# A change to a kernel

A Trainium2 kernel in raw Bass. Each change is traced through the code before it is run; then its result is given, and at the end why.

## The inputs

From the reference program:

~~~python
D_MODEL = 1024
BATCH = 1
SEQ = 256
DEPTH = 2
CHUNK = 64
Q_BLOCK = 128
N_MIXERS = 2
N_RET_LAYERS = (DEPTH + 1) // 2
N_DIFF_LAYERS = DEPTH // 2
MIX_WIDTH = D_MODEL
MEM_LEN = 256
MEM_HEADS = 4
MEM_HEAD_DIM = 64
MEM_WIDTH = MEM_HEADS * MEM_HEAD_DIM
MAIN_WIDTH = MIX_WIDTH - MEM_WIDTH
RET_HEADS = 6
RET_V_DIM = MAIN_WIDTH // RET_HEADS
RET_QK_DIM = RET_V_DIM // 2
DIFF_HEADS = 6
DIFF_HEAD_DIM = MAIN_WIDTH // (2 * DIFF_HEADS)
DIFF_V_DIM = 2 * DIFF_HEAD_DIM
IN_WIDTH = 3 * MAIN_WIDTH + MEM_WIDTH
FFN_DIM = -(-8 * D_MODEL // (3 * 256)) * 256
EPS = 1e-6
DEPTH_2 = 1
HEAD_DIM = 64
SSD_HEADS = 16
SSD_GROUPS = 2
SSD_STATE = 128
SSD_CONV = 4
SSD_CHUNK = 128
SSD_WIDTH = SSD_HEADS * HEAD_DIM
SSD_BC_WIDTH = SSD_GROUPS * SSD_STATE
SSD_XBC_WIDTH = SSD_WIDTH + 2 * SSD_BC_WIDTH
FOX_HEADS = 16
FOX_WIDTH = FOX_HEADS * HEAD_DIM
MIX_WIDTH_2 = SSD_WIDTH + FOX_WIDTH
D_FF = 2816
FFN_CONV = 3
NORM_EPS = 1e-6
Z_END = SSD_WIDTH
XBC_END = Z_END + SSD_XBC_WIDTH
def setup_inputs(seed=0):
    out = dict(first_inputs(seed))
    for name, value in second_inputs(seed + 1).items():
        if name != "x":
            out[name + "_2"] = value
    return out
def setup_inputs(seed=0):
    import zlib
    import numpy as np
    out = dict(_drawn_inputs(seed))
    spreads = {}
    factors = {'mem_norm_w': 8.0,
     'mem_q_norm_w': 8.0,
     'mem_k_norm_w': 8.0,
     'ret_gn_w': 3.983,
     'diff_q_norm_w': 5.045,
     'diff_k_norm_w': 5.384,
     'diff_lambda_q2': 8.0,
     'diff_subln_w': 5.259,
     'norm_mix_w_2': 4.131,
     'ssd_conv_b_2': 14.709,
     'ssd_norm_w_2': 24.561,
     'fox_q_norm_w_2': 22.566,
     'fox_k_norm_w_2': 8.0,
     'norm_ffn_w_2': 5.796,
     'ffn_conv_b_2': 6.099,
     'ssd_d_2': 64.0}
    for name, (base, spread) in spreads.items():
        noise = np.random.default_rng([zlib.crc32(name.encode()), seed]).standard_normal(out[name].shape)
        drawn = base * np.exp(spread * noise) if base else spread * noise
        out[name] = jnp.asarray(drawn.astype(out[name].dtype))
    for name, factor in factors.items():
        out[name] = (out[name] * factor).astype(out[name].dtype)
    return out
~~~

## The kernel

This version passes the check below. Parts that the changes do not touch are left out, as marked.

~~~python
import math
from contextlib import ExitStack
import numpy as np
import concourse.bass as bass
from concourse import mybir
P = 128
T = 256
DM = 1024
KT = DM // P
FF = 2816
FT = FF // P
RING = 4
AHEAD = 3
EPS = 1e-6
MASKED = 1e30
LAMBDA_INIT = 0.8 - 0.6 * math.exp(-0.3)
# ... lines 17 to 40 left out
CCOL, _at = {}, 0
for _n, _w in CONSTS:
    CCOL[_n] = _at
    _at += _w
NCONST = _at
def constants():
    c = np.zeros((P, NCONST), np.float32)
    def put(name, a):
        c[:, CCOL[name]:CCOL[name] + a.shape[1]] = a
# ... lines 50 to 57 left out
    put("causal", causal)
    put("means64", np.tile(np.kron(np.eye(2), np.full((64, 1), 1 / 64)), 16))
    put("means128", np.full((P, 32), 1 / 128))
    spread = np.zeros((32, P))
    for half in range(2):
        spread[half, 64 * half:64 * half + 64] = -1
        spread[2 + half, 64 * half:64 * half + 64] = 1
# ... lines 65 to 71 stand in the diff
        self.name, self.n, self.blocks, self.ring0, self.out0 = name, n, blocks, ring0, out0
        self.per = len(blocks)
        self.group = 8 // n if name[:2] == "ob" else 1
        self.outs = n // self.per * self.group
        self.banks = 2 if name[:2] in ("in", "oa") else 4
        self.body, self.turns = body, n // body
        self.inputs = OUT_INPUTS.get(name, list(range(sum(blocks))))
    def tile(self, i, c):
        g = self.ring0 + c
        return g % RING, g + self.body * i
# ... lines 82 to 101 left out
        before = self.out0 - 1
        return (before if before % 2 == b else before - 1) + 1
def phases():
    at, out, all_, widths = 0, 0, {}, []
    for name, n, blocks, body in PHASES:
        p = all_[name] = Phase(name, n, blocks, body, at, out)
        at, out = at + n, out + p.outs
        widths += [b * P for b in blocks] * (n // p.per)
    return all_, widths
def plans():
    plan = {0: [[] for _ in range(28)], 1: [[] for _ in range(28)], 2: [[] for _ in range(61)]}
    def at(layer, slot, kind, *key):
        plan[layer][slot].append((kind, *key))
    def norm(layer, slot, tile, soon=False):
        at(layer, slot, "squares", tile)
        at(layer, slot + 1, "norm", tile)
        plan[layer][slot + 2].insert(0, ("spread", tile))
        if soon:
            at(layer, slot + 2, "norm_soon", tile)
        else:
            plan[layer][slot + 3].insert(0, ("norm_out", tile))
    def unit(layer, slot, kind, h, maps=1):
# ... lines 124 to 129 left out
    def mem_pairs(layer):
        for pair in range(2):
# ... lines 132 to 134 left out
            for n in range(2):
                at(layer, slot + 1, "softmax", "mem", 2 * pair + n, 0)
                at(layer, slot + 1 + n, "weights", "mem", 2 * pair + n)
# ... lines 138 to 143 stand in the diff
    norm(0, 2, 18)
    norm(0, 4, 24)
    mem_pairs(0)
    for n, slot in enumerate((5, 6, 9, 10, 13, 14)):
        at(0, slot, "turn", 6 + n)
    for j, slot in enumerate((10, 12, 14)):
        at(0, slot + 1, "ret_out", 2 * j)
        at(0, slot + 2, "ret_out", 2 * j + 1)
        at(0, slot, "ret_scores", 2 * j)
        at(0, slot, "ret_scores", 2 * j + 1)
    for k in (6, 7):
        at(0, 11, "mix", k)
# ... lines 156 to 165 stand in the diff
        norm(1, slot, t)
    norm(1, 16, 6 + 64, True)
    norm(1, 23, 10 + 64, True)
# ... lines 169 to 171 left out
    for n, slot in enumerate((11, 12, 17, 18, 19, 20)):
# ... lines 173 to 175 left out
        first, soft, turned, last = slots
# ... lines 177 to 180 left out
    for h, slot in enumerate((9, 11, 13, 15, 18, 20)):
        for m in range(2):
            at(1, slot, "scores", "diff", h, m)
    for k, slot in ((6, 11), (7, 11), (0, 19), (1, 19), (2, 23), (3, 23), (4, 26), (5, 26)):
# ... lines 185 to 188 left out
    for s, slot in enumerate((13, 14, 14, 15, 15)):
# ... lines 190 to 213 left out
    for g, slot in ((0, 28), (1, 40)):
# ... lines 215 to 219 left out
def program(nc, x_in, mem_in, params_in, consts_in, w, out):
# ... lines 221 to 223 left out
    PH, WIDTH = phases()
    PLAN = plans()
    NRING = len(WIDTH)
    MUL, ADD, SUB = ALU.mult, ALU.add, ALU.subtract
    ds = bass.ds
    with ExitStack() as ctx:
        def sb(name, cols, dt=f32):
            return ctx.enter_context(nc.sbuf_tensor(name, [P, cols], dt))
# ... lines 232 to 236 left out
        act_hi = sb("act_hi", FT * T, f32r)
# ... lines 238 to 241 left out
        u = sb("u", 44 * T)
        v_tok = sb("v_tok", 2 * DM)
        x_tok = sb("x_tok", 2 * DM)
        par = sb("par", NPARAM)
        con = sb("con", NCONST)
        scratch = sb("scratch", 4 * T)
        sq = scratch[:, 0:2 * T]
# ... lines 249 to 255 stand in the diff
        rstd = sb("rstd", T)
        halo = con[:, CCOL["dist"]:CCOL["dist"] + 2 * 264]
        negmax, rowsum, rrow = sb("negmax", 4), sb("rowsum", 4), sb("rrow", 4)
        lam = sb("lam", 8)
        tmp = sb("tmp", 3072)
        roots_b = sb("roots_b", 512)
        spread_r = sb("spread_r", 4 * P, f32r)
        root_hi, root_parts = sb("root_hi", P, f32r), sb("root_parts", P, f32r)
        bank = [ctx.enter_context(nc.psum_tensor(f"bank{b}", [P, 512], f32)) for b in range(8)]
# ... lines 265 to 286 left out
        tile_done = sem("tile_done")
# ... lines 288 to 294 left out
        sq_done, ss_done = sem("sq_done"), sem("ss_done")
        xh_done, xl_done = sem("xh_done"), sem("xl_done")
        ms_done, ln_done, root_done = sem("ms_done"), sem("ln_done"), sem("root_done")
# ... lines 298 to 303 left out
        np_sq, np_ms, np_ln, np_rt, np_nt, np_out = (sem(f"norm_{s}") for s in ("sq", "ms", "ln", "rt", "nt", "out"))
# ... lines 305 to 313 left out
        lam_in, lam_ps, lam_e, lam_done = sem("lam_in"), sem("lam_ps"), sem("lam_e"), sem("lam_done")
        small_zero = sem("small_zero")
        dve_small, act_small, pe_small = sem("dve_small"), sem("act_small"), sem("pe_small")
# ... lines 317 to 325 left out
        def tile(buf, k, width=T):
            return buf[:, ds(k * T, width)]
        def two(buf, h):
            return buf[:, h * T:(h + 1) * T]
        def pcol(name, k=0, rows=P):
            return par[0:rows, ds(k + PCOL[name], 1)]
        def cmat(name, width=P):
            return con[:, CCOL[name]:CCOL[name] + width]
        def eps(which, rows=P):
# ... lines 335 to 341 left out
        NORMS = [("mem", "kv", act_hi, act_lo), ("attn0", "in0", xw_hi, xw_lo), ("ffn0", "up0", xw_hi, xw_lo),
# ... lines 343 to 346 left out
        SPEC = {(0, 20): ("means64", 1.0, 0, "memk0", 0), (0, 24): ("means64", 1.0, 0, "memk1", 0),
# ... lines 348 to 363 left out
        SLOPE = [2.0 ** (-8.0 * (h + 1) / DIFF_HEADS) for h in range(DIFF_HEADS)]
# ... lines 365 to 372 left out
        for layer in range(3):
# ... lines 374 to 396 left out
        def arrived(eng, layer, t):
# ... lines 398 to 406 left out
            else:
                order = ORDER[f"in{layer}"]
                last = order.index(t)
                eng.wait_ge(out_ready, PH[f"in{layer}"].out0 + last + 1)
        def mixed_tile(eng, layer, k):
# ... lines 412 to 417 left out
            if layer == 2 and k < 8:
                eng.wait_ge(np_out, number["norm", ("group_norm", 2, k // 4)] + 1)
# ... lines 420 to 423 left out
            elif layer == 2:
                eng.wait_ge(fx_out, k - 8 + 1)
# ... lines 426 to 431 stand in the diff
                unit_head[n_] = number["weights", key_[:3]]
                unit_ends[n_] = key_[1] != "diff" or key_[3] == 1
        @block.sync
        def _(sp):
            def load(ph, i, c, body):
                slot = (ph.ring0 + c) % RING
                g = ph.ring0 + c + body * i
# ... lines 439 to 454 left out
            sp.dma_start(ring_raw[:, 0:half], w["kv"][ds(0, P), 0:half]).then_inc(half_loaded, 16)
            sp.dma_start(ring_raw[:, half:DM], w["kv"][ds(0, P), half:DM]).then_inc(w_loaded[0], 16)
# ... lines 457 to 461 left out
            sp.dma_start(con[:, 0:early], consts_in[:, 0:early]).then_inc(ones_loaded, 16)
# ... lines 463 to 467 left out
            sp.dma_start(con[:, early:NCONST], consts_in[:, early:NCONST]).then_inc(con_loaded, 16)
            load_kv(6)
            load_kv(7)
            for name, n, _, _ in PHASES:
                ph = PH[name]
                body = 12 if ph.per == 3 else 4
# ... lines 474 to 489 left out
        def _(pe):
            mm = nc.tensor.matmul
            def project(ph, i, c, hi, lo, ready):
# ... lines 493 to 517 left out
                last.then_inc(tile_done, 1)
            def project_group(layer):
                ph = PH[f"ob{layer}"]
                ks = DM // P // ph.group
                for c in range(ph.n):
                    slot, g = ph.tile(0, c)
                    pe.wait_ge(lo_done, g + 1)
                    for j in range(ph.group):
# ... lines 526 to 529 left out
                        for k in range(ks):
# ... lines 531 to 536 left out
                            mm(b, w_hi, tile(act_lo, t), start=False, stop=False)
                            last = mm(b, w_lo, tile(act_hi, t), start=False, stop=k == ks - 1)
                        if j < ph.group - 1:
                            last.then_inc(ob_done, 1)
                        else:
                            last.then_inc(tile_done, 1)
            def mean_square(q):
# ... lines 544 to 555 stand in the diff
                if ph.turns > 1:
                    with pe.Fori(1, ph.turns) as i:
                        for c in range(ph.body):
                            project(ph, i, c, hi, lo, ready)
            def stream_ready(q):
                return lambda k: pe.wait_ge(xl_done, KT * q + k + 1)
# ... lines 562 to 566 left out
            def bank4_free():
                if issued["norm"]:
                    pe.wait_ge(np_out, issued["norm"])
# ... lines 570 to 576 left out
            def norm(layer, t):
# ... lines 578 to 585 left out
                if (layer, t) == (2, 20):
                    pe.wait_ge(act_small, 7)
# ... lines 588 to 599 left out
            def group_norm(layer, g):
                pe.wait_ge(gs_sum, 4 * g + 4)
                bank4_free()
                mm(bank[4][:, 0:T], cmat("ones512"), gsum, start=True, stop=True).then_inc(np_ms, 1)
# ... lines 604 to 618 left out
            def ret_scores(layer, h):
# ... lines 620 to 642 left out
            def scores(layer, kind, h, m):
# ... lines 644 to 662 left out
            def fox_scores(layer, p):
                q0, k0 = 20 + p, 28 + p
                pe.wait_ge(dve_small, 9)
                pe.wait_ge(np_out, norm_of(2, k0) + 1)
                pe.wait_ge(np_out, norm_of(2, q0) + 1)
                if p:
                    pe.wait_ge(fx_pt, 2 * p)
# ... lines 670 to 677 stand in the diff
                        mm(bank[2 + n][:, a:a + width], u[r0:r0 + 64, q0 * T + it * P:q0 * T + (it + 1) * P],
                           u[r0:r0 + 64, k0 * T:k0 * T + width], start=False, stop=False)
                for n in range(2):
                    mm(diagonals(bank[2 + n]), ident_r[:, :], both(mask_r), start=False, stop=True).then_inc(fx_s, 1)
            def fox_weights(layer, p):
# ... lines 683 to 698 left out
            def weights(layer, kind, h):
# ... lines 700 to 705 left out
                blocks_ = [0, 2, 1, 3] if kind == "mem" else [0, 1, 2]
# ... lines 707 to 709 left out
            def values(layer, kind, h):
# ... lines 711 to 713 left out
                    return
                f = number["fill", (layer, t)]
# ... lines 716 to 721 stand in the diff
                    values_causal(o, tok(v_tok, h * P, P, 0), tok(v_tok, h * P, P, 1), p, sm_o)
                    return
                pe.wait_ge(tr_out, number["turn", (0, (22 if layer == 0 else 26) + h // 2)] + 1)
                for tt in range(2):
                    for half in range(2):
                        c0 = (0 if layer == 0 else 2 * P) + (h - 1 + half) * 64
                        last = mm(o[64 * half:64 * half + 64, 0:T], tok(x_tok, c0, 64, tt),
# ... lines 729 to 737 left out
            def small_steps(layer, s):
# ... lines 739 to 741 left out
                pe.wait_ge(dve_small, 7)
# ... lines 743 to 748 left out
            def ssd_decay(layer, h):
                pe.wait_ge(dve_small, 9)
                if h == 0:
                    pe.wait_ge(rstd_done, 6)
# ... lines 753 to 760 stand in the diff
                if p == 0:
                    pe.wait_ge(cb_done, 2)
                bank5_free()
                issued["pair"] = p + 1
                for tt, (q, width) in enumerate(((0, T), (P, P))):
                    for n in range(2):
# ... lines 767 to 773 stand in the diff
            def follow(layer, slot0):
                def then(c):
                    for kind, *key in PLAN[layer][slot0 + c]:
                        if kind in DO:
                            DO[kind](layer, *key)
                return then
# ... lines 780 to 790 stand in the diff
                project_group(layer)
                run(f"up{layer}", xw_hi, xw_lo, stream_ready(q + 1), q + 1)
                run(f"down{layer}", act_hi, act_lo, ffn_ready(layer))
        @block.scalar
        def _(act):
            A = nc.scalar.activation
            def ln_and_exp():
                nc.scalar.preload_act_table_set("natural_log_exp_and_others")
            def split_hi(ph, i, c):
                g0 = ph.ring0 + c + AHEAD
                slot, use, g = g0 % RING, g0 // RING + (ph.body // RING) * i, g0 + ph.body * i
                known = type(i) is int
                if known:
                    if g >= NRING:
                        return
                    use = g // RING
                    slot = g % RING
                width = WIDTH[g] if known else DM
                act.wait_ge(w_loaded[slot], 16 * (use + 1))
                if not (known and g < RING):
                    act.wait_ge(tile_done, g - RING + 1)
                A(ring_hi[:, slot * DM:slot * DM + width], ring_raw[:, slot * DM:slot * DM + width],
                  ACT.Copy).then_inc(hi_done, 1)
            def stream_hi(q, m, src):
                name, _, hi, _ = NORMS[q]
                A(tile(hi, m), tile(src, m), ACT.Copy, scale=pcol(name, m)).then_inc(xh_done, 1)
            def stream_square(q, m, src):
                r = KT * q + m
                if r >= 2:
                    act.wait_ge(ss_done, r - 1)
                A(two(sq, r % 2), tile(src, m), ACT.Square).then_inc(sq_done, 1)
            def stream(q, m, src):
                if q == 6 and m == 0:
                    act.wait_ge(mix_lo, so_far["mix"])
                stream_hi(q, m, src)
                stream_square(q, m, src)
            def inverse_root(q):
                act.wait_ge(ms_done, q + 1)
                A(logs, bank[7][:, 0:T], ACT.Ln, bias=eps(0)).then_inc(ln_done, 1)
                act.wait_ge(ln_done, q + 1)
                if q:
                    act.wait_ge(out_ready, PH[NORMS[q][1]].out0)
                A(rstd[:, :], logs, ACT.Exp, scale=-0.5).then_inc(root_done, 1)
            def run(name, after=None, q=None, unrolled=False, end=None):
                ph = PH[name]
# ... lines 836 to 842 stand in the diff
                            after(ph, i, c)
                if peeled < ph.turns:
                    with act.Fori(peeled, ph.turns) as i:
                        for c in range(ph.body):
                            split_hi(ph, i, c)
# ... lines 848 to 866 left out
            def ffn_split(p, h, f):
                act.wait_ge(prod_done, p + 1)
                A(tile(act_hi, f), two(prod, h), ACT.Copy).then_inc(ffn_hi, 1)
            def silu_gate(p, h, src):
                if not (type(p) is int and p < 2):
                    act.wait_ge(prod_done, p - 1)
                A(two(gate_s, h), src, ACT.Silu).then_inc(silu_done, 1)
# ... lines 874 to 883 left out
            def last_tap(n, taps, j, n_conv, b):
# ... lines 885 to 888 left out
                A(two(tap_a, b), halo[:, b * 264 + 4:b * 264 + 260], ACT.Identity,
                  scale=pcol(wname, j * taps + taps - 1), bias=pcol(bname, j)).then_inc(conv_a, 1)
# ... lines 891 to 922 left out
            def norm(layer, t):
                _, scale, e, _, _ = SPEC[layer, t]
# ... lines 925 to 934 left out
            def decays(layer, h):
                act.wait_ge(con_loaded, 16)
                A(u[:, DECAY + h * 384:DECAY + (h + 1) * 384], cmat("distT", 384), ACT.Exp, scale=LG[h]).then_inc(r_dec, 1)
            def slopes(layer, h):
                act.wait_ge(r_pt, RET_HEADS)
                A(u[:, DECAY + h * 384:DECAY + (h + 1) * 384], cmat("dist", 384), ACT.Copy,
                  scale=SLOPE[h]).then_inc(sloped, 1)
            def ret_out(layer, h):
                act.wait_ge(r_o, h + 1)
                A(tile(u, 37 + h), bank[6][:, 0:T], ACT.Copy).then_inc(r_out, 1)
            def gate_silu(layer, n):
                arrived(act, 0, 13 + 2 * n)
                a = (12 + 2 * n) * T
                A(u[:, a:a + 2 * T], u[:, a:a + 2 * T], ACT.Silu).then_inc(r_gate, 1)
                if n == 2:
                    ln_and_exp()
            def scores(layer, kind, h, m):
# ... lines 952 to 957 left out
                for it, (a, width) in enumerate([(0, T), (T, T)] if kind == "mem" else [(0, P), (P, T)]):
                    c = 2 * (n % 2) + it
                    last = A(p[:, a:a + width], src[:, a:a + width], ACT.Exp, bias=negmax[:, c:c + 1],
                             scale=1.0 if kind == "mem" else -1.0, accum_out=rowsum[:, c:c + 1])
                last.then_inc(sm_e, 1)
            def weights(layer, kind, h):
# ... lines 964 to 968 left out
                A(probs_t(hd)[:, 0:width], bank[5][:, 0:width], ACT.Copy).then_inc(sm_pt, 1)
            def mix(layer, k):
                t = mixed_tile(act, layer, k)
                A(tile(act_hi, k), tile(u, t), ACT.Copy).then_inc(mix_hi, 1)
            def c_times_b(layer, _):
                act.wait_ge(cb_ps, 2)
                for g in range(2):
                    A(cb[:, g * 384:(g + 1) * 384], bank[4 + g][:, 0:384], ACT.Copy).then_inc(cb_done, 1)
            def small_steps(layer, s):
                z, neg = small[:, 0:T], small[:, T:2 * T]
                if s == 1:
                    act.wait_ge(dve_small, 2)
                    A(neg, neg, ACT.Exp).then_inc(act_small, 1)
                    act.wait_ge(act_small, 1)
                    A(neg, neg, ACT.Ln, bias=eps(3, 80)).then_inc(act_small, 1)
# ... lines 984 to 991 stand in the diff
                    A(tok_dt, bank[4][:, 32:64], ACT.Copy).then_inc(act_small, 1)
            def ssd_decay(layer, h):
                act.wait_ge(ss_bc, h + 1)
                if h == 0:
                    act.wait_ge(act_small, 7)
# ... lines 997 to 1002 left out
            def fox_scores(layer, p):
# ... lines 1004 to 1010 left out
            def fox_weights(layer, p):
                for n in range(2):
# ... lines 1013 to 1015 left out
                    A(fox_pt(n), bank[2 + n][:, 0:384], ACT.Copy).then_inc(fx_pt, 1)
            def exact_copies():
                act.wait_ge(con_loaded, 16)
                for dst, name, width in ((ident_r, "ident", P), (mask_r, "causal", P), (pick_r, "pick", 32)):
                    A(dst[:, :], cmat(name, width), ACT.Copy).then_inc(exact, 1)
                for d in range(4):
                    A(spread_r[:, d * P:(d + 1) * P], cmat("spread"), ACT.Copy,
                      scale=con[:, CCOL["groups"] + d:CCOL["groups"] + d + 1]).then_inc(exact, 1)
            def silu_z(layer, _):
# ... lines 1025 to 1030 stand in the diff
                    act.wait_ge(gs_sum, t)
                if t == 4:
                    act.wait_ge(np_ms, number["norm", ("group_norm", 2, 0)] + 1)
                A(gsq if t % 4 else gsum, tile(u, 8 + t), ACT.Square).then_inc(gs_sq, 1)
# ... lines 1035 to 1041 stand in the diff
                        before(c)
                    for kind, *key in PLAN[layer][slot0 + c]:
                        if kind in DO:
                            DO[kind](layer, *key)
# ... lines 1046 to 1051 left out
            for half, loaded, done in ((0, half_loaded, first_hi), (1, w_loaded[0], hi_done)):
                act.wait_ge(loaded, 16)
                a = half * DM // 2
                A(ring_hi[:, a:a + DM // 2], ring_raw[:, a:a + DM // 2], ACT.Copy).then_inc(done, 1)
# ... lines 1056 to 1080 stand in the diff
                if layer < 2:
                    run(f"up{layer}", swiglu(layer), q + 1)
                    ln_and_exp()
                    run(f"down{layer}", into_stream(q + 2), unrolled=True)
            run("up2", conv_swiglu, 6, end=lambda: ffn_split(3 * FT - 1, 1, FT - 1))
            run("down2", None, unrolled=True)
        @block.gpsimd
        def _(pool):
# ... lines 1089 to 1094 stand in the diff
                        pool.wait_ge(ms_done, q)
                    G.tensor_copy(sqsum, two(sq, r % 2)).then_inc(ss_done, 1)
                else:
                    pool.wait_ge(ss_done, r)
                    G.tensor_tensor(sqsum, sqsum, two(sq, r % 2), ADD).then_inc(ss_done, 1)
            def lo(p, h, f):
                pool.wait_ge(ffn_hi, p + 1)
                G.tensor_tensor(tile(act_lo, f), two(prod, h), tile(act_hi, f).bitcast(f32), SUB).then_inc(ffn_lo, 1)
# ... lines 1103 to 1106 left out
            def conv_ffn():
                def product(i, h):
# ... lines 1109 to 1113 left out
                    G.tensor_tensor(two(prod, h), conv_out[:, T:2 * T], two(gate_s, h), MUL).then_inc(prod_done, 1)
# ... lines 1115 to 1120 left out
            def mix(layer, k):
                pool.wait_ge(mix_hi, number["mix", (layer, k)] + 1)
                G.tensor_tensor(tile(act_lo, k), tile(u, mixed_tile(None, layer, k)),
                                tile(act_hi, k).bitcast(f32), SUB).then_inc(mix_lo, 1)
            def ssd_square(layer, t):
                pool.wait_ge(gs_sq, t + 1)
                if t % 4 == 0:
                    pool.nop().then_inc(gs_sum, 1)
# ... lines 1129 to 1150 left out
        def _(dve):
            V = nc.vector
            def split_lo(ph, i, c):
                g0 = ph.ring0 + c + AHEAD
                slot, g = g0 % RING, g0 + ph.body * i
                known = type(i) is int
                if known:
                    if g >= NRING:
                        return
                    slot = g % RING
                width = WIDTH[g] if known else DM
                dve.wait_ge(hi_done, g + 1)
                a, b = slot * DM, slot * DM + width
                V.tensor_tensor(ring_lo[:, a:b], ring_raw[:, a:b], ring_hi[:, a:b].bitcast(f32), SUB).then_inc(lo_done, 1)
            def stream_lo(q, m, src):
                name, _, hi, lo = NORMS[q]
                dve.wait_ge(xh_done, KT * q + m + 1)
                V.scalar_tensor_tensor(tile(lo, m), tile(src, m), pcol(name, m), tile(hi, m).bitcast(f32),
                                       MUL, SUB).then_inc(xl_done, 1)
            def refine(q):
                dve.wait_ge(root_done, q + 1)
                v = bank[7][:, 0:T]
                V.scalar_tensor_tensor(v, v, eps(0), rstd[:, :], ADD, MUL).then_inc(newton, 1)
                dve.wait_ge(newton, 2 * q + 1)
                V.tensor_tensor(v, v, rstd[:, :], MUL).then_inc(newton, 1)
                dve.wait_ge(newton, 2 * q + 2)
                V.scalar_tensor_tensor(rstd[:, :], v, -3.0, rstd[:, :], ADD, MUL).then_inc(rstd_done, 1)
                dve.wait_ge(rstd_done, q + 1)
            def run(name, evac, after=None, q=None, unrolled=False, before=None, before_split=None, end=None):
                ph = PH[name]
                peeled = ph.turns if unrolled else 1
                def step(i, c):
# ... lines 1183 to 1189 stand in the diff
                        dve.wait_ge(tile_done, ph.tile(i, c)[1] + 1)
                        evac(ph, i, c, bank[ph.bank(i, c)][:, 0:T])
                    if before_split:
                        before_split(ph, i, c)
                    if name != "kv":
                        split_lo(ph, i, c)
# ... lines 1196 to 1206 left out
            def kv_evac(ph, i, c, ps):
                V.tensor_tensor(tile(u, 20 + ph.out(i, c) - ph.out0), ps, rstd[:, :], MUL).then_inc(out_ready, 1)
# ... lines 1209 to 1216 left out
            def group_into_stream(layer, q):
                ph = PH[f"ob{layer}"]
                for c in range(ph.n):
                    for j in range(ph.group):
                        m = ph.group * c + j
                        if j < ph.group - 1:
                            dve.wait_ge(ob_done, sum(PH[f"ob{l}"].outs - PH[f"ob{l}"].n for l in range(layer))
                                        + (ph.group - 1) * c + j + 1)
                        else:
                            dve.wait_ge(tile_done, ph.tile(0, c)[1] + 1)
# ... lines 1227 to 1304 left out
            def norm(layer, t):
# ... lines 1306 to 1316 left out
            def norm_out(layer, t):
                _, scale, _, name, k = SPEC[layer, t]
# ... lines 1319 to 1328 left out
            def group_out(layer, g):
# ... lines 1330 to 1338 left out
            def ret_scores(layer, h):
# ... lines 1340 to 1345 left out
            def gated(layer, n):
# ... lines 1347 to 1351 left out
            def scores(layer, kind, h, m):
# ... lines 1353 to 1376 left out
            def softmax(layer, kind, h, m):
# ... lines 1378 to 1391 left out
                elif m == 1:
# ... lines 1393 to 1396 left out
                    for it, (a, width) in enumerate([(0, P), (P, T)]):
                        last = V.scalar_tensor_tensor(p[:, a:a + width], first[:, a:a + width],
                                                      rrow[:, c0 + it:c0 + it + 1], p[:, a:a + width], MUL, ADD)
                    last.then_inc(sm_n, 1)
            def values(layer, kind, h):
                t, full = filled(layer, kind, h)
                if full:
                    dve.wait_ge(sm_o, number["weights", (layer, kind, h)] + 1)
# ... lines 1405 to 1410 stand in the diff
                    dve.wait_ge(dve_small, 1)
                    V.scalar_tensor_tensor(neg, z, -1.0, z, MUL, ALU.min).then_inc(dve_small, 1)
                if s == 2:
                    dve.wait_ge(act_small, 3)
                    dve.wait_ge(small_zero, 2)
                    V.scalar_tensor_tensor(dt[0:16], z[0:16], 0.0, neg[0:16], ALU.max, ADD).then_inc(dve_small, 1)
                    V.scalar_tensor_tensor(lg[64:80], z[64:80], 0.0, neg[64:80], ALU.min, SUB).then_inc(dve_small, 1)
                    dve.wait_ge(dve_small, 4)
                    V.tensor_scalar(lg[0:16], dt[0:16], lam[0:16, 5:6], -1.0, MUL, MUL).then_inc(dve_small, 1)
                    V.memset(neg, 1.0).then_inc(dve_small, 1)
                    dve.wait_ge(dve_small, 6)
# ... lines 1422 to 1430 stand in the diff
                    dve.wait_ge(cb_done, 2)
                dve.wait_ge(ss_e, h + 1)
# ... lines 1433 to 1438 left out
            def ssd_skip(layer, t):
                dve.wait_ge(ss_y, t + 1)
                y = tile(u, 8 + t)
                V.scalar_tensor_tensor(y, y, pcol("skip", t), bank[5][:, 0:T], MUL, ADD).then_inc(ss_s, 1)
            def fox_scores(layer, p):
# ... lines 1444 to 1461 left out
            def ssd_gate(layer, t):
                dve.wait_ge(ss_s, t + 1)
# ... lines 1464 to 1470 stand in the diff
            def follow(layer, slot0, kinds):
                def steps(ph, i, c):
                    for kind, *key in PLAN[layer][slot0 + c]:
                        if kind in kinds:
# ... lines 1475 to 1483 stand in the diff
            dve.wait_ge(weights_loaded, 16)
            V.tensor_scalar(residual, residual, -0.5, None, MUL).then_inc(weighted, 1)
            dve.wait_ge(weighted, 1)
            for m in range(2):
                stream_lo(0, m, u)
            for half, hi, done in ((0, first_hi, first_lo), (1, hi_done, lo_done)):
                dve.wait_ge(hi, 1)
                a = half * DM // 2
                V.tensor_tensor(ring_lo[:, a:a + DM // 2], ring_raw[:, a:a + DM // 2],
                                ring_hi[:, a:a + DM // 2].bitcast(f32), SUB).then_inc(done, 1)
            for m in range(2, KT):
                stream_lo(0, m, u)
            for g in range(1, AHEAD):
                split_lo(PH["kv"], 0, g - AHEAD)
            dve.wait_ge(par_loaded, 16)
            for name, width, s_ in carried:
                cols = par[:, PCOL[name]:PCOL[name] + width]
# ... lines 1501 to 1509 stand in the diff
                last = V.tensor_tensor(lam[0:64, s:s + 1], par[0:64, lc + 2 * s:lc + 2 * s + 1],
                                       par[0:64, lc + 2 * s + 1:lc + 2 * s + 2], MUL)
            last.then_inc(lam_in, 1)
            dve.wait_ge(con_loaded, 16)
            for layer in range(3):
                q = LAST_Q[layer]
                if layer == 1:
                    dve.wait_ge(lam_e, 1)
# ... lines 1518 to 1523 stand in the diff
                    if layer == 2:
                        ssd_conv(ph, i, c)
                    follow(layer, 0, MIDDLE)(ph, i, c)
                n_in = PH[f"in{layer}"].n
# ... lines 1528 to 1542 left out
def kernel(**inputs):
# ... lines 1544 to 1547 left out
    w["kv"] = np.concatenate([column_tiles(a["w_mem_kv"][l]) for l in range(2)])
    def interleaved(m, n):
        return column_tiles(m).reshape(2, n, P, -1).transpose(1, 0, 2, 3).reshape(2 * n * P, -1)
    def rows(m, name):
# ... lines 1552 to 1571 left out
    def put(name, v):
        par[0:v.shape[0], PCOL[name]:PCOL[name] + v.shape[1]] = v
# ... lines 1574 to 1600 left out
    put("eps", np.tile(np.array([[EPS, 64 * EPS, EPS / (1 - LAMBDA_INIT) ** 2, 1.0]], np.float32), (P, 1)))
# ... lines 1602 to 1614 left out
~~~

## The check

Each version is built for the chip and then run in the instruction-level simulator with its race detector on. The run must end, and the outputs must be finite and agree with the reference within bounds. A version can fail by a data race, a semaphore race, a deadlock, NaN or inf, wrong values, a read of memory that it has not written, or a refusal by the build. The simulator fills memory that was never written with NaN and refuses most reads of bytes that still belong to an earlier tile.

## Change 1, to the kernel above

~~~diff
--- before.py
+++ after.py
@@ -65,7 +65,7 @@
     put("spread", np.tile(spread, (4, 1)))
     low = np.isin(np.arange(P) % 32, (2, 3))[:, None]
     put("groups", np.concatenate([np.kron(np.eye(4), np.ones((32, 1))), low], 1))
-    put("pick", np.kron(np.eye(2), np.tile(np.eye(32)[:, :16], (2, 1))))
+    put("pick", np.kron(np.diag([1, -1]), np.tile(np.eye(32)[:, :16], (2, 1))))
     return c
 class Phase:
     def __init__(self, name, n, blocks, body, ring0, out0):
@@ -138,6 +138,7 @@
                 at(layer, slot, "scores", "mem", 2 * pair + n, 0)
     for n, t in enumerate((22, 23, 26, 27)):
         at(0, n, "turn", t)
+    at(0, 1, "lam", 0)
     for h in range(RET_HEADS):
         at(0, h, "decays", h)
     norm(0, 0, 20)
@@ -156,10 +157,10 @@
     norm(0, 13, 37)
     norm(0, 15, 39)
     norm(0, 17, 41)
+    for half_, slot, kind in ((0, 18, "gated"), (1, 19, "gated_soon"), (2, 20, "gated")):
+        at(0, 20 if half_ == 2 else 18, "gate_silu", half_)
+        at(0, slot, kind, half_)
     for half_, slot in ((0, 19), (1, 19), (2, 20)):
-        at(0, slot, "gate_silu", half_)
-    for half_, slot in ((0, 19), (1, 19), (2, 20)):
-        at(0, slot, "gated", half_)
         at(0, slot, "mix", 2 * half_)
         at(0, slot, "mix", 2 * half_ + 1)
     for t, slot in ((18, 2), (0, 3), (6, 5), (2, 7), (8, 9), (4, 13), (10, 15), (8 + 64, 20)):
@@ -249,7 +250,7 @@
         sqsum = scratch[:, 2 * T:3 * T]
         logs = scratch[:, 3 * T:4 * T]
         small = scratch[0:80, :]
-        small_r = sb("small_r", T, f32r)
+        small_r = act_hi[:, 20 * T:22 * T]
         ident_r, mask_r, pick_r = sb("ident_r", P, f32r), sb("mask_r", P, f32r), sb("pick_r", 32, f32r)
         gsum, gsq = sqsum, logs
         cb = u[:, 16 * T:19 * T]
@@ -426,6 +427,14 @@
             else:
                 eng.wait_ge(sm_out, number["fill", (layer, t)] + 1)
             return t
+        def split_steps(ph, i, c):
+            if ph.name != "kv":
+                return [(i, c)]
+            s = ph.body * i + c
+            return [divmod(t, ph.body) for t in ([0, 1] if s == 0 else [s + 1]) if t < ph.n]
+        def x_steps(i, c):
+            s = 4 * i + c - 1
+            return (2 * s, 2 * s + 1) if 0 <= s < KT // 2 else ()
         unit_head, unit_ends = {}, {}
         for (name_, key_), n_ in number.items():
             if name_ == "scores":
@@ -544,12 +553,19 @@
                 if q == 0:
                     pe.wait_ge(ones_loaded, 16)
                 pe.wait_ge(ss_done, KT * (q + 1))
+                if q == 0:
+                    mm(bank[7][:, 0:T], cmat("ones1024"), sqsum, start=True, stop=False)
+                    pe.wait_ge(sq_done, KT)
+                    for r in (KT - 2, KT - 1):
+                        last = mm(bank[7][:, 0:T], cmat("ones1024"), two(sq, r % 2), start=False, stop=r == KT - 1)
+                    last.then_inc(ms_done, 1)
+                    return
                 mm(bank[7][:, 0:T], cmat("ones1024"), sqsum, start=True, stop=True).then_inc(ms_done, 1)
             def run(name, hi, lo, ready, q=None, then=None):
                 ph = PH[name]
                 for c in range(ph.body):
                     project(ph, 0, c, hi, lo, ready)
-                    if c == (1 if name == "kv" else 0) and q is not None:
+                    if c == (2 if name == "kv" else 0) and q is not None:
                         mean_square(q)
                     if then:
                         then(c)
@@ -670,8 +686,7 @@
                 blocks_ = [(0, 0, P), (1, P, T)]
                 for n in range(2):
                     pick = pick_r[:, 16 + 2 * p + n:17 + 2 * p + n].to_broadcast([P, P])
-                    for it, a, width in blocks_:
-                        mm(bank[2 + n][:, a:a + width], pick, small_r[:, 0:width], start=it == 0, stop=False)
+                    mm(bank[2 + n][:, 0:T + P], pick, small_r[:, 0:T + P], start=True, stop=False)
                 for it, a, width in blocks_:
                     for n in range(2):
                         r0 = 64 * n
@@ -716,6 +731,8 @@
                 pe.wait_ge(sm_pt, hd + 1)
                 if f:
                     pe.wait_ge(sm_out, f)
+                else:
+                    pe.wait_ge(lam_e, 1)
                 o, p = bank[6], probs_t(hd)
                 if kind == "diff":
                     pe.wait_ge(tr_out, number["turn", (1, 12 + h)] + 1)
@@ -753,8 +770,7 @@
                 else:
                     pe.wait_ge(ss_e, h)
                 pick = pick_r[:, h:h + 1].to_broadcast([P, P])
-                mm(bank[7][:, 0:T], pick, small_r[:, 0:T], start=True, stop=False)
-                mm(bank[7][:, T:T + P], pick, small_r[:, P:T], start=False, stop=False)
+                mm(bank[7][:, 0:T + P], pick, small_r[:, P:2 * T], start=True, stop=False)
                 mm(diagonals(bank[7]), mask_r[:, :], both(ident_r), start=False, stop=True).then_inc(ss_bc, 1)
             def ssd_out(layer, p):
                 pe.wait_ge(ss_p, 2 * p + 2)
@@ -767,7 +783,12 @@
                         last = mm(bank[5][64 * n:64 * n + 64, q:T], tok(x_tok, (2 * p + n) * 64, 64, tt),
                                   ssd_w(n)[:, tt * T:tt * T + width], start=tt == 0, stop=tt == 1)
                 last.then_inc(ss_y, 1)
+            def lam_sums(layer, _):
+                pe.wait_ge(lam_in, 1)
+                mm(bank[6][:, 0:2], con[0:64, CCOL["ones1024"]:CCOL["ones1024"] + P], lam[0:64, 0:2],
+                   start=True, stop=True).then_inc(lam_ps, 1)
             DO = {"norm": norm, "spread": spread, "group_norm": group_norm, "turn": turn, "ret_scores": ret_scores, "ret_out": ret_out,
+                  "lam": lam_sums,
                   "scores": scores, "weights": weights, "values": values, "cb": c_times_b, "small": small_steps,
                   "ssd_decay": ssd_decay, "ssd_out": ssd_out, "fox_scores": fox_scores,
                   "fox_weights": fox_weights, "fox_values": fox_values}
@@ -780,11 +801,6 @@
             run("kv", act_hi, act_lo, stream_ready(0), 0)
             for layer in range(3):
                 q = LAST_Q[layer]
-                if layer == 1:
-                    pe.wait_ge(lam_in, 1)
-                    mm(bank[5][:, 0:2], con[0:64, CCOL["ones1024"]:CCOL["ones1024"] + P], lam[0:64, 0:2],
-                       start=True, stop=True).then_inc(lam_ps, 1)
-                    pe.wait_ge(lam_e, 1)
                 n_in = PH[f"in{layer}"].n
                 run(f"in{layer}", xw_hi, xw_lo, stream_ready(q), q, follow(layer, 0))
                 run(f"oa{layer}", act_hi, act_lo, mixed_ready(layer), None, follow(layer, n_in))
@@ -836,7 +852,8 @@
                 peeled = ph.turns if unrolled else 1
                 for i in range(peeled):
                     for c in range(ph.body):
-                        split_hi(ph, i, c)
+                        for j, d in split_steps(ph, i, c):
+                            split_hi(ph, j, d)
                         if c == 0 and i == 0 and q is not None:
                             inverse_root(q)
                         if after:
@@ -984,8 +1001,10 @@
                     A(lam[0:16, 5:6], pcol("a_log", 0, 16), ACT.Exp).then_inc(act_small, 1)
                 if s == 3:
                     act.wait_ge(dve_small, 7)
-                    A(small_r[0:16, :], z[0:16], ACT.Copy).then_inc(act_small, 1)
-                    A(small_r[64:80, :], z[64:80], ACT.Copy, scale=-1.0).then_inc(act_small, 1)
+                    for rows in (0, 64):
+                        A(small_r[rows:rows + 16, :].rearrange("p (t d c) -> p t d c", t=2, d=2),
+                          z[rows:rows + 16].rearrange("p (t c) -> p t c", t=2).unsqueeze(2).to_broadcast([16, 2, 2, P]),
+                          ACT.Copy).then_inc(act_small, 1)
                 if s == 4:
                     act.wait_ge(pe_small, 1)
                     A(tok_neg, bank[4][:, 0:32], ACT.Copy, scale=-1.0).then_inc(act_small, 1)
@@ -1025,6 +1044,9 @@
                 arrived(act, 2, 7)
                 A(u[:, 0:8 * T], u[:, 0:8 * T], ACT.Silu).then_inc(z_silu, 1)
                 ln_and_exp()
+            def lam_exp(layer, _):
+                act.wait_ge(lam_ps, 1)
+                A(lam[:, 2:4], bank[6][:, 0:2], ACT.Exp, scale=1024.0).then_inc(lam_e, 1)
             def ssd_square(layer, t):
                 act.wait_ge(ss_g, t + 1)
                 if t:
@@ -1035,7 +1057,7 @@
             DO = {"squares": squares, "norm": norm, "group_norm": group_norm, "turn": turn, "decays": decays, "slopes": slopes,
                   "ret_out": ret_out, "gate_silu": gate_silu, "scores": scores, "weights": weights, "mix": mix,
                   "cb": c_times_b, "small": small_steps, "ssd_decay": ssd_decay, "z_silu": silu_z,
-                  "ssd_square": ssd_square, "fox_scores": fox_scores, "fox_weights": fox_weights}
+                  "ssd_square": ssd_square, "fox_scores": fox_scores, "fox_weights": fox_weights, "lam": lam_exp}
             def follow(layer, slot0, before=None):
                 def after(ph, i, c):
                     if before:
@@ -1056,25 +1078,19 @@
             for m in range(2, KT):
                 act.wait_ge(mem_loaded[m // 2], 16)
                 stream_hi(0, m, u)
-                if m >= 6:
-                    stream_square(0, m - 6, u)
             for g in range(1, AHEAD):
                 split_hi(PH["kv"], 0, g - AHEAD)
-                for m in range(3 * g - 1, 3 * g + 2):
+                for m in range(4 * g - 4, 4 * g):
                     stream_square(0, m, u)
             act.wait_ge(par_loaded, 16)
             def kv_after(ph, i, c):
-                if i == 0:
+                for m in x_steps(i, c):
                     act.wait_ge(x_loaded, 16)
-                    for m in (2 * c, 2 * c + 1):
-                        stream(1, m, x)
+                    stream(1, m, x)
             run("kv", kv_after, 0, unrolled=True)
             exact_copies()
             for layer in range(3):
                 q = LAST_Q[layer]
-                if layer == 1:
-                    act.wait_ge(lam_ps, 1)
-                    A(lam[:, 2:4], bank[5][:, 0:2], ACT.Exp, scale=1024.0).then_inc(lam_e, 1)
                 run(f"in{layer}", follow(layer, 0, ssd_conv if layer == 2 else None), q)
                 run(f"oa{layer}", follow(layer, PH[f"in{layer}"].n))
                 group_into_stream(layer, q + 1)
@@ -1089,6 +1105,10 @@
             G = nc.gpsimd
             def squares(q, m):
                 r = KT * q + m
+                if q == 0 and m >= KT - 2:
+                    pool.wait_ge(ss_done, r)
+                    pool.nop().then_inc(ss_done, 1)
+                    return
                 pool.wait_ge(sq_done, r + 1)
                 if m == 0:
                     if q:
@@ -1183,7 +1203,8 @@
                     if before:
                         before(ph, i, c)
                     if name == "kv":
-                        split_lo(ph, i, c)
+                        for j, d in split_steps(ph, i, c):
+                            split_lo(ph, j, d)
                     if c % ph.per == ph.per - 1:
                         if type(i) is int and i == 0 and c == 0 and q is not None:
                             refine(q)
@@ -1405,6 +1426,10 @@
                     V.tensor_copy(tile(u, t), bank[6][:, 0:T]).then_inc(sm_out, 1)
             def small_steps(layer, s):
                 z, neg, dt, lg = (small[:, k * T:(k + 1) * T] for k in range(4))
+                def doubled(m):
+                    return m.rearrange("p (t c) -> p t c", t=2).unsqueeze(2).to_broadcast([16, 2, 2, P])
+                def blocks4(m):
+                    return m.rearrange("p (t d c) -> p t d c", t=2, d=2)
                 if s == 0:
                     dve.wait_ge(out_ready, PH["in2"].out0 + 13)
                     V.tensor_scalar(z, z, pcol("small_b", 0, 80), None, ADD).then_inc(dve_small, 1)
@@ -1422,9 +1447,10 @@
                     V.tensor_tensor_scan(z, neg, lg, 0.0, MUL, ADD).then_inc(dve_small, 1)
                 if s == 3:
                     dve.wait_ge(act_small, 5)
-                    V.tensor_tensor(small_r[32:48, :], z[0:16], small_r[0:16, :].bitcast(f32), SUB).then_inc(dve_small, 1)
-                    V.scalar_tensor_tensor(small_r[96:112, :], z[64:80], -1.0, small_r[64:80, :].bitcast(f32),
-                                           MUL, SUB).then_inc(dve_small, 1)
+                    V.tensor_tensor(blocks4(small_r[32:48, :]), doubled(z[0:16]), blocks4(small_r[0:16, :].bitcast(f32)),
+                                    SUB).then_inc(dve_small, 1)
+                    V.tensor_tensor(blocks4(small_r[96:112, :]), doubled(z[64:80]), blocks4(small_r[64:80, :].bitcast(f32)),
+                                    SUB).then_inc(dve_small, 1)
             def ssd_weights(layer, h):
                 s = ssd_w(h)
                 if h == 0:
@@ -1464,7 +1490,7 @@
                 dve.wait_ge(z_silu, 1)
                 y = tile(u, 8 + t)
                 V.tensor_tensor(y, y, tile(u, t), MUL).then_inc(ss_g, 1)
-            DO = {"norm": norm, "norm_out": norm_out, "norm_soon": norm_out, "group_out": group_out, "ret_scores": ret_scores, "gated": gated, "scores": scores,
+            DO = {"norm": norm, "norm_out": norm_out, "norm_soon": norm_out, "group_out": group_out, "ret_scores": ret_scores, "gated": gated, "gated_soon": gated, "scores": scores,
                   "softmax": softmax, "values": values, "small": small_steps, "ssd_weights": ssd_weights,
                   "ssd_skip": ssd_skip, "ssd_gate": ssd_gate, "fox_scores": fox_scores, "fox_probs": fox_probs,
                   "fox_values": fox_values}
@@ -1475,9 +1501,8 @@
                             DO[kind](layer, *key)
                 return steps
             EARLY = {"norm_out", "softmax", "ssd_weights", "ssd_skip", "fox_probs"}
-            MIDDLE = {"group_out"}
+            MIDDLE = {"group_out", "gated_soon"}
             LATE = set(DO) - EARLY - MIDDLE
-            V.memset(small_r[:, :].bitcast(f32), 0.0).then_inc(small_zero, 1)
             carried = [("memq0", 2, 64.0), ("memk0", 2, 1.0), ("gn", 6, 1.0), ("diffq", 1, -64.0), ("diffk", 1, 1.0),
                        ("subln", 1, OUT), ("ssdn", 8, 1.0), ("foxq", 1, 64.0), ("foxk", 1, 1.0)]
             residual = par[:, PCOL["attn0"]:PCOL["memq0"]]
@@ -1501,9 +1526,8 @@
                 V.tensor_scalar(cols, cols, -0.5 * s_, None, MUL).then_inc(weighted, 1)
             dve.wait_ge(weighted, len(carried) + 1)
             def kv_after(ph, i, c):
-                if i == 0:
-                    for m in (2 * c, 2 * c + 1):
-                        stream_lo(1, m, x)
+                for m in x_steps(i, c):
+                    stream_lo(1, m, x)
             run("kv", kv_evac, kv_after, 0, unrolled=True)
             lc = PCOL["lam"]
             for s in range(2):
@@ -1518,6 +1542,8 @@
                     V.tensor_scalar(lam[:, 4:5], lam[:, 3:4], lam[:, 2:3], LAMBDA_INIT, SUB, SUB).then_inc(lam_done, 1)
                     dve.wait_ge(lam_done, 1)
                 if layer == 2:
+                    dve.wait_ge(tile_done, PH["in2"].ring0)
+                    V.memset(small_r.bitcast(f32), 0.0).then_inc(small_zero, 1)
                     V.memset(halo, 0.0).then_inc(halo_zero, 1)
                     dve.wait_ge(halo_zero, 1)
                 def middle(ph, i, c):
~~~

### Trace

1. The diff in order.
 - `pick`: second block becomes -1.
 - Plan: `("lam", 0)` at layer 0 slot 1. `gate_silu` 0 and 1 move to slot 18, 2 stays at 20; `gated` 0 at 18, `gated_soon` 1 at 19, `gated` 2 at 20.
 - `small_r` becomes `act_hi[:, 20T:22T]`, 512 columns.
 - `split_steps` and `x_steps` reschedule the kv ring splits and the x stream.
 - PE `mean_square(0)` reads `sqsum` and both `sq` halves, after kv tile 2.
 - `fox_scores` and `ssd_decay`: one 384-column matmul into banks 2/3 and 7.
 - `values`: waits `lam_e` when `f` is 0.
 - `lam_sums` and `lam_exp`: bank 6, `lam_in`, `lam_ps`, `lam_e`. The layer 1 block is removed.
 - ACT prelude: squares regrouped. Pool: nops for r = 6, 7.
 - `small_steps` s=3: doubled layout on ACT and DVE.
 - DVE: `small_r` memset moves to layer 2.

2. kv splits. `load_kv(7)` and the old `(2c, 2c+1)` over KT=8 give n=8, body=4. Step 0 gives t=0,1, so g=3,4. Step 1 gives t=2, g=5; step 4 gives g=8; step 6 gives t=7, g=10; step 7 gives t=8, which `t < ph.n` drops. The set 3..10 is complete and in order, so `hi_done` and `lo_done` keep their numbering. in0 then starts at 8+0+3=11.

3. Can g=4 at step 0 block? ACT waits `tile_done` 1. PE tile 0 needs only `first_lo` 1, `lo_done` 1 and the mem stream, all produced before kv. DVE waits `hi_done` 5 and then refines. PE runs tiles 0..2 on prelude splits, reaches `mean_square`, and tile 3 needs g=3, split already by DVE before its refine. ACT step 3 wants `tile_done` 4, which that permits. Tile 4 is the first bank reuse of four and needs evacuation 0, which follows refine(0), fed by `ms_done` 1. The load waits are left out, but splitting earlier does not lengthen them. No cycle is found.

4. Squares for q=0. Prelude g=1 makes m 0..3, g=2 makes 4..7: eight in all. Pool sums r=0..5. At r=6 it waits `ss_done` 6 and a nop makes 7; at r=7 it makes 8. A sequencer nop is not a completion signal by the Trainium skill's PSUM page; does that expose anything? The nop signs for no Pool work: its preceding sum was already awaited through `ss_done` 6, an engine increment. PE waits `ss_done` 8 and reads `sqsum`, then waits `sq_done` 8 and reads `sq[0]`, `sq[1]`, start only on the first and stop on the last. The mean is whole.

5. Is `sq[0]` overwritten while PE reads it? ACT's r=8 waits only `ss_done` 7, which the nop meets early. However `x_steps(0,0)` has s=-1 and returns nothing, and `inverse_root(0)` at step 0 waits `ms_done` 1, incremented by the last PE matmul. The first x square runs at step 1. Pool's overwrite of `sqsum` waits `ms_done` 1. Steps 1..4 give m pairs (0,1) to (6,7), with i=1,c=0 the last. The early nop signal is thus harmless.

6. `lam`. DVE makes `lam_in` after its kv run, and that run needs PE only up to tile 7, while PE waits in in0 slot 1. ACT waits `lam_ps` in the same slot and writes columns 2:4. DVE's read in layer 1 still waits `lam_e`. Bank 6: printed users are `values` and `ret_out`. The first fill's values wait `lam_e`; `ret_out` begins at slot 11. Bodies of `turn` and `mem_pairs` are left out, so their banks and exact slots cannot be checked; printed lines show no bank 6 use between. `ones1024` was awaited at `mean_square(0)`.

7. Gates. Layer 0 has 28 slots, 20 for in0 and 8 for oa0. DVE at slot 18 waits on a silu that needs output 13 evacuated. Could that output arrive at slot 19 and hang? ORDER is left out. Turns of tiles 6..11 end at slot 14, which suits gates being last, with tile 13 near slot 15 and 15 near 17. `gated_soon` runs at slot 19 in `middle`, inside in0. `norm(0,15,39)` puts its `norm_out` at 18, before it; 41's is early at 20, before `gated` 2. Order 0,1,2 is kept, and so is the mix order. Whether the left-out numbering uses the kind name cannot be seen.

8. `small_r` aliasing. Layer 1's down phase uses act_hi tiles 20 and 21. DVE waits `tile_done` of `PH["in2"].ring0`, which counts every tile of down1; PE's reads are over, and ACT's and Pool's uses preceded them. Layer 2 mixes use tiles 0..15 (4096 columns). `conv_swiglu` writes 20, and the `end` of `run("up2", ...)` writes 21, only in up2, behind products of PE tiles issued after all fox scores. The memset fills all 128 rows, so unused rows are zero. DVE waits `small_zero` 2 before `dve_small` 3, and ACT's write waits `dve_small` 7. One increment moved and none was lost.

9. Layout. (t,d,c) = (2,2,128) stores [t0,t0,t1,t1]. Fox needs t0 then t0,t1: columns 0:384 give t0,t0,t1. SSD needs t0,t1 then t1: columns 128:512 give t0,t1,t1. Both are 384 fp32 columns, 1536 bytes in one 2 KiB bank, and start covers them all once.

10. Sign. Rows 64..79 now hold +z and rows 96..111 z-hi, while pick is -1 for columns 16..31: the product is still -z. Is pick used by the PE small step? It waits `dve_small` 7, before `small_r` is finished, so it does not use `small_r`; its `0:32` and `32:64` outputs fit two token blocks of 16 heads, where pick's first half is unchanged. The lines are left out.

11. Operands. Source and destination have three free dims, the middle source step 0. The Trainium skill's DVE scalar page names three 3-D patterns for tensor_tensor, with partitions apart by the SBUF page. The two inputs share quadrant 0, then quadrant 2. ACT still makes two increments, so `act_small` 5 holds, and DVE still ends at 9.

12. Weighing. No printed line yields a certain fault. The riskiest new access is ACT's reuse of `sq` while PE reads it, closed by `act.wait_ge(ms_done, q + 1)` before the first x step; next are bank 6 and the gate order, whose deciding lines are partly unseen. The forecast is that the version passes.

Verdict before the run: it passes the check (chance of passing: 84 in 100).

### Result

The version passed the check. It also gave the right result on a Trainium2 chip.

## Why change 1 passed

A near version failed with a semaphore race:

~~~text
SemaphoreRace: Activation (I-7911) waits for semaphore $122 ss_done >= 6, which can be met by Pool (I-9874) (incremented it to 6) and also by Pool (I-9875) (incremented it to 7), Pool (I-9876) (incremented it to 8): on hardware the wait may pass after either.
~~~

From that version to this one:

~~~diff
--- before.py
+++ after.py
@@ -1107,4 +1107,5 @@
                 r = KT * q + m
                 if q == 0 and m >= KT - 2:
+                    pool.wait_ge(ss_done, r)
                     pool.nop().then_inc(ss_done, 1)
                     return
~~~

The easiest place to break was the count in `ss_done`. For q=0, Pool sums squares 0 to 5 and covers 6 and 7 with `pool.nop().then_inc(ss_done, 1)`. ACT reuses the two halves of `sq`: at r=7, `act.wait_ge(ss_done, r - 1)` asks for 6, meaning that Pool's r=5 sum has read `sq[1]`.

A nop runs on the sequencer, which by the Trainium skill's PSUM page waits only for prior instructions to be dispatched. Its increment can therefore land while a sum is still running. The added `pool.wait_ge(ss_done, r)` holds the first nop until 6 is reached by the sums themselves, and the second until 7. Each value then has one possible source.

The near version lacks that line. Its message names ACT's wait for `ss_done >= 6`, which Pool I-9874 meets at 6 and I-9875 and I-9876 could also meet. The latter two are likely the nops; the message does not print their opcodes. An early pass would let ACT overwrite `sq[1]` under Pool's read.

The next reuse is also ordered: `inverse_root(0)` waits `ms_done` 1 before the first x square, so PE has read both halves of `sq`. Pool's restart of `sqsum` waits for it too.

The rule comes from the message and that skill page. The full version also ran correctly on a chip; the near version's chip behaviour was not run.

The trace in hindsight. The forecast was right. Step 4 decided it: the preceding sum is awaited through `ss_done` 6, an engine increment, so the nop signs for no unfinished work. It did not name ACT's r=7 wait for 6, the wait that the near version broke; step 5 covered the r=8 reuse through `ms_done`.

Steps 3, 6, 7 and 10 leaned on left-out lines: the ring loads, the bank and exact slots of `turn` and `mem_pairs`, ORDER and the numbering of `gated_soon`, and the PE small step. The pass settles these for the check, and the chip run gave the right result as well.

To carry over. When a change drops a compute instruction and puts its increment on a nop, check that the nop's own engine first knows its earlier increments on that semaphore complete, by a wait or an explicit drain, or that the nop is ordered after every wait that the early count could meet.
